# Two-layer transformer trunk with stick-breaking and softmax attention and SwiGLU

A Trainium2 kernel in Tile, and a series of changes to it. Each change is traced through the code, then its result is given.

The kernel runs two layers over 256 tokens of width 1024: two attention branches with gates, an output projection, a SwiGLU feed-forward and two layer norms. Weights arrive by SP DMA as 122 granules of [128, 1024] per layer; ScalarE copies each but the first two into a float32r hi part and VectorE subtracts to get the lo part, in two rings of 10304 columns, and `mm3` multiplies as three products on TensorE. Most of the work between matmuls is written as Python generators, called lines here. `weave.t` models TensorE time, `tick` (called in `mm3`) steps every line whose due time has passed, and `finish` steps only the lines given to it, so this model fixes the order in which instructions are written. The framework derives semaphores and slot waits from the tile accesses; `taken` hands the psB banks from one attention line to the next.

## The inputs

The reference program's inputs, by name, type and shape:

~~~text
x: float32 [1, 256, 1024]
w_in: float32 [2, 1024, 5120]
w_branch_sb: float32 [2, 512, 1024]
w_branch_moba: float32 [2, 512, 1024]
w_out: float32 [2, 1024, 1024]
ln_mix_g: float32 [2, 1024]
ln_mix_b: float32 [2, 1024]
w_ffn_gate: float32 [2, 1024, 2816]
w_ffn_up: float32 [2, 1024, 2816]
w_ffn_down: float32 [2, 2816, 1024]
ln_ffn_g: float32 [2, 1024]
ln_ffn_b: float32 [2, 1024]
~~~

## The kernel

This version passes the check below.

~~~python
from contextlib import ExitStack
import concourse.bass as bass
import concourse.tile as tile
from concourse import mybir
from concourse._compat import with_exitstack
F32 = mybir.dt.float32
F32R = mybir.dt.float32r
AF = mybir.ActivationFunctionType
OP = mybir.AluOpType
AX = mybir.AxisListType
PSUM = bass.MemoryType.PSUM
P = 128
DEPTH = 2
D = 1024
S = 256
KC = D // P
DH = 64
WIDTH = 512
NPAIR = 4
D_FF = 2816
NFC = D_FF // P
ROPE = 16
THETA = 500000.0
ALPHA = (2 * DEPTH) ** 0.25
EPS = 1e-5
NEG = -1e30
GCOLS = 1024
NG_LAYER = 122
EARLY = [*range(8), 8, 14, 9, 15, 20, 24, 21, 25, *range(10, 14), *range(16, 20), 22, 23, *range(26, 40)]
NACT = 12
NWIDE = 4
NTOK_FC = 4
class Weave:
    def __init__(self):
        self.t = self.act_t = self.dve_t = self.pool_t = 0.0
        self.sides = []
        self.busy = False
    def act(self, e, n, f, *args, **kw):
        f(*args, **kw)
        self.act_t = max(self.act_t, e) + n / 1200.0 + ACT_FIXED
        return self.act_t + HOP
    def dve(self, e, n, f, *args, **kw):
        f(*args, **kw)
        self.dve_t = max(self.dve_t, e) + n / 960.0 + DVE_FIXED
        return self.dve_t + HOP
    def pool(self, e, f, *args, **kw):
        f(*args, **kw)
        self.pool_t = max(self.pool_t, e) + 0.3
        return self.pool_t + HOP
    def add(self, gen, due=0.0, last=False):
        side = [gen, due]
        self.sides.insert(len(self.sides) if last or not self.sides else len(self.sides) - 1, side)
        return side
    def _step(self, side):
        self.busy = True
        try:
            side[1] = next(side[0])
        except StopIteration:
            self.sides.remove(side)
        self.busy = False
    def tick(self):
        if self.busy:
            return
        for side in list(self.sides):
            while side in self.sides and side[1] <= self.t:
                self._step(side)
    def start(self, gen):
        side = self.add(gen)
        if not self.busy:
            self._step(side)
        return side
    def finish(self, sides):
        left = [s for s in sides if s in self.sides]
        while left:
            side = min(left, key=lambda s: s[1])
            self._step(side)
            left = [s for s in left if s in self.sides]
class WeightStream:
    def __init__(self, nc, pool, w, total, weave, rings):
        self.nc, self.pool, self.w, self.total, self.weave = nc, pool, w, total, weave
        self.loaded, self.split = 0, NWHOLE
        self.done = -1
        self.current = 0
        self.rings = rings
        self._lay()
        self.dma_t = 1.7
        self.raw, self.parts, self.there, self.ready = {}, {}, {}, {}
    def _lay(self):
        self.place, self.after, there, c = [], [], [], 0
        for g in range(self.total):
            c += (shift(g % NG_LAYER) - c) % LINES
            if c + GCOLS > RING:
                c = shift(g % NG_LAYER)
            hit = [m for m, b in there if b < c + GCOLS and c < b + GCOLS]
            there = [(m, b) for m, b in there if m not in hit] + [(g, c)]
            self.place.append(c)
            self.after.append(max(hit, default=-1))
            c += GCOLS
    def _pieces(self, g):
        n = 2 if g < 4 else 1
        c = GCOLS // n
        return [slice(i * c, (i + 1) * c) for i in range(n)]
    def load(self, upto, between=lambda g, i: None):
        while self.loaded < min(upto, self.total):
            g = self.loaded
            t = self.pool.tile([P, GCOLS], F32, tag="raw", name=f"raw{g}", bufs=NRAW)
            for i, sl in enumerate(self._pieces(g)):
                self.nc.sync.dma_start(t[:, sl], self.w[place(g), :, sl])
                between(g, i)
            self.raw[g] = t
            self.dma_t = max(self.dma_t, self.ready.get(g - NRAW, 0.0) + 0.5) + 1.46
            self.there[g] = self.dma_t + 1.0
            self.loaded += 1
    def line(self):
        nc, weave = self.nc, self.weave
        while self.split < self.total:
            g = self.split
            ahead = g - self.current
            if self.after[g] > self.done:
                yield weave.t + 0.1
                continue
            if ahead >= LEAD and max(weave.dve_t, weave.act_t) > weave.t + BACKLOG:
                yield weave.t + 0.2
                continue
            self.load(g + NRAW)
            if ahead > 0:
                yield self.there[g]
            hi, lo = (ring[:, self.place[g]:self.place[g] + GCOLS] for ring in self.rings)
            t = self.raw.pop(g)
            n = GCOLS // len(self._pieces(g))
            for sl in self._pieces(g):
                e = weave.act(self.there[g], n, nc.scalar.copy, hi[:, sl], t[:, sl])
            if g - self.current > 0:
                yield e
            for sl in self._pieces(g):
                e = weave.dve(e, n, nc.vector.tensor_sub, lo[:, sl], t[:, sl], hi[:, sl].bitcast(F32))
            self.parts[g], self.ready[g] = (hi, lo), e
            self.split += 1
            self.load(g + 1 + NRAW)
    def used(self, g):
        self.done = max(self.done, g)
    def take(self, g):
        self.current = max(self.current, g)
        while self.split <= g:
            self.weave._step(self.side)
        self.weave.t = max(self.weave.t, self.ready[g])
        return self.parts[g]
LINES = 64
RING = 10 * GCOLS + LINES
NRAW = 6
NWHOLE = 2
X_AFTER = {(0, 1): ((1, 0), (0, 1)), (1, 1): ((1, 1), (0, 2)), (2, 1): ((1, 2),)}
NSPLIT = 10
HOLD = 8
N_WARM = 6
LEAD = 2
BACKLOG = 0.37
HOP = 0.21
ACT_FIXED = 0.08
DVE_FIXED = 0.06
MARGIN = 0.29
def place(g):
    l, r = divmod(g, NG_LAYER)
    return l * NG_LAYER + (EARLY[r] if r < len(EARLY) else r)
def shift(r):
    if 8 <= r < 16 or 24 <= r < 48 or 64 <= r < 100:
        return 16
    return 0
@with_exitstack
def hybrid_trunk_kernel(ctx: ExitStack, tc: tile.TileContext, w, xT_in, x_in, ln_in,
                        ident_in, mask_in, rope_in, out):
    nc = tc.nc
    big = ctx.enter_context(tc.tile_pool(name="big", bufs=1))
    wpool = ctx.enter_context(tc.tile_pool(name="wpool", bufs=1))
    acts = ctx.enter_context(tc.tile_pool(name="acts", bufs=NACT))
    const = ctx.enter_context(tc.tile_pool(name="const", bufs=1))
    work = ctx.enter_context(tc.tile_pool(name="work", bufs=1))
    small = ctx.enter_context(tc.tile_pool(name="small", bufs=2))
    psM = ctx.enter_context(tc.tile_pool(name="psM", bufs=2, space=PSUM))
    psC = ctx.enter_context(tc.tile_pool(name="psC", bufs=2, space=PSUM))
    psB = ctx.enter_context(tc.tile_pool(name="psB", bufs=2, space=PSUM))
    ctx.enter_context(tc.manual_schedule())
    def unit(name, shape, dt=F32):
        return acts.tile(shape, dt, tag="u4", name=name)
    def pair_tiles(name, shape):
        return tuple(unit(f"{name}_{n}", shape, F32R) for n in ("hi", "lo"))
    def small_work(name, shape):
        return work.tile(shape, F32, tag="T", name=name, bufs=3)
    def wide_work(name, dt=F32):
        return work.tile([P, 2, 384], dt, tag="A", name=name, bufs=NWIDE)
    def bankM(name, shape):
        return psM.tile(shape, F32, tag="M", name=name)
    def bankC(name, shape):
        return psC.tile(shape, F32, tag="C", name=name)
    taken = [False]
    def banksB(name):
        return psB.tile([P, 2, 512], F32, tag="B", name=name)
    def turnB():
        while taken[0]:
            yield weave.t + 0.1
        taken[0] = True
    few = big.tile([P, 32], F32, name="few")
    zero, mhalf = few[:, 0:1], few[:, 1:2]
    xT_hi = big.tile([P, KC, S], F32R, name="xT_hi")
    xT_lo = big.tile([P, KC, S], F32R, name="xT_lo")
    xs = [big.tile([P, D], F32, name=f"x{t}") for t in range(2)]
    whi = big.tile([P, RING], F32R, name="whi")
    rope = big.tile([P, 2, 2, ROPE], F32, name="rope")
    wlo = big.tile([P, RING], F32R, name="wlo")
    weave = Weave()
    ws = WeightStream(nc, wpool, w, DEPTH * NG_LAYER, weave, (whi, wlo))
    act, dve, pool = weave.act, weave.dve, weave.pool
    xT_raw = [unit(f"xT_raw{t}", [P, KC, P]) for t in range(2)]
    ident = const.tile([P, P], F32, name="ident")
    ends = const.tile([P, 384], F32, name="ends")
    mask = const.tile([P, 2, P], F32, name="mask")
    warm = small.tile([P, 1], F32, tag="nmu", name="warm")
    nc.gpsimd.memset(ends, 0.0)
    nc.gpsimd.memset(ends[:, P - 1::2 * P], 1.0)
    nc.vector.memset(zero, 0.0)
    nc.vector.memset(mhalf, -0.5)
    nc.scalar.activation(warm, zero, AF.Sigmoid)
    idle = unit("idle", [P, 512], F32R)
    nc.vector.memset(idle.bitcast(F32), 0.0)
    busy = bankC("busy", [P, 512])
    for i in range(N_WARM):
        nc.tensor.matmul(busy, idle[:, :P], idle, start=True, stop=True)
    def load_xT(t, ks):
        nc.sync.dma_start(xT_raw[t][:, ks, :], xT_in[:, t, ks, :])
    def split_xT(t, ks):
        n = (ks.stop - ks.start) * P
        hi = xT_hi[:, ks, t * P:(t + 1) * P]
        e = act(ws.dma_t, n, nc.scalar.copy, hi, xT_raw[t][:, ks, :])
        dve(e, n, nc.vector.tensor_sub, xT_lo[:, ks, t * P:(t + 1) * P], xT_raw[t][:, ks, :], hi.bitcast(F32))
    kcs = [slice(0, 2), slice(2, 4), slice(4, 8)]
    ws.side = weave.add(ws.line(), last=True)
    load_xT(0, kcs[0])
    def between(g, i):
        for t, k in X_AFTER.get((g, i), ()):
            load_xT(t, kcs[k])
    ws.load(4, between)
    for k in range(2):
        for t in range(2):
            split_xT(t, kcs[k])
    for k in range(4, KC, 2):
        split_xT(0, slice(k, k + 2))
        ws.take(k // 2)
        split_xT(1, slice(k, k + 2))
    weave.t = 4.5
    def late_loads():
        nc.sync.dma_start(ident, ident_in)
        nc.sync.dma_start(rope, rope_in)
        nc.sync.dma_start(mask, mask_in)
        yield 60.0
        for t in range(2):
            nc.sync.dma_start(xs[t], x_in[t * P:(t + 1) * P, :])
    weave.add(late_loads(), 12.0)
    def mm(o, a, b, start, stop):
        nc.tensor.matmul(o, a, b, start=start, stop=stop)
        n = 1
        for d in b.shape[1:]:
            n *= d
        weave.t += (max(n, 256) / 2400.0 + 0.002) * a.shape[0] / P
    def mm3(o, s_hi, s_lo, m_hi, m_lo, start, stop):
        mm(o, s_hi, m_hi, start, False)
        mm(o, s_hi, m_lo, False, False)
        mm(o, s_lo, m_hi, False, stop)
        weave.tick()
    def transpose(o, a):
        nc.tensor.transpose(o, a, ident)
        weave.t += 0.11
    def pe_after(e):
        weave.t = max(weave.t, e)
    def pe_done():
        return weave.t + HOP
    def split_line(hi, lo, src, n, e):
        e = act(e, n, nc.scalar.copy, hi, src)
        yield e
        return dve(e, n, nc.vector.tensor_sub, lo, src, hi.bitcast(F32))
    def split_to(hi, lo, src, n):
        return weave.start(split_line(hi, lo, src, n, pe_done()))
    def whole(o, g, t, first):
        raw = ws.raw[g].rearrange("p (k c) -> p k c", k=2)
        for k in range(2):
            nc.tensor.matmul(o, xT_raw[t][:, 2 * g + k, :], raw[:, k, :], start=first and k == 0, stop=False)
            weave.t += 4 * WIDTH / 2400.0
            weave.tick()
    def tok_major(o, g, t, first, last, k0):
        if g < NWHOLE:
            return whole(o, g, t, first)
        hi, lo = ws.take(g)
        hi = hi.rearrange("p (k c) -> p k c", k=2)
        lo = lo.rearrange("p (k c) -> p k c", k=2)
        for k in range(2):
            ts = slice(t * P, (t + 1) * P)
            mm3(o, xT_hi[:, k0 + k, ts], xT_lo[:, k0 + k, ts], hi[:, k, :], lo[:, k, :],
                first and k == 0, last and k == 1)
    def both_tokens(name, g0, put):
        acc = [banksB(f"{name}{t}")[:, 0, :] if g0 == 4 else bankM(f"{name}{t}", [P, WIDTH]) for t in range(2)]
        order = ((0, 0), (1, 0), (0, 1), (1, 1), (0, 2), (1, 2), (0, 3)) if g0 <= 4 else \
            ((0, 0), (0, 1), (0, 2), (1, 0), (1, 1), (0, 3), (1, 2))
        for t, k in order + ((1, 3),):
            tok_major(acc[t], g0 + k, t, k == 0, k == 3, 2 * k)
            if t == 1:
                ws.used(g0 + k)
            if k == 3:
                put(t, acc[t])
    def feat_major(o, g):
        hi, lo = ws.take(g)
        hi = hi.rearrange("p (k c) -> p k c", k=KC)
        lo = lo.rearrange("p (k c) -> p k c", k=KC)
        for k in range(KC):
            mm3(o, hi[:, k, :], lo[:, k, :], xT_hi[:, k, :], xT_lo[:, k, :], k == 0, k == KC - 1)
        ws.used(g)
    def token_out(o, g, t, s_hi, s_lo, first, last):
        hi, lo = ws.take(g)
        ts = slice(t * P, (t + 1) * P)
        for c0, ps in o:
            cs = slice(c0, c0 + ps.shape[-1])
            mm3(ps, s_hi[:, ts], s_lo[:, ts], hi[:, cs], lo[:, cs], first, last)
    ROWS = [slice(h * DH, (h + 1) * DH) for h in range(2)]
    def scaled_line(hi, lo, src, n, c, e):
        e = act(e, n, nc.scalar.activation, hi, src, AF.Copy, scale=c)
        yield e
        return dve(e, n, nc.vector.scalar_tensor_tensor, lo, src, c, hi.bitcast(F32), op0=OP.mult, op1=OP.subtract)
    def rope_line(name, ps, t, put):
        tmp = small_work(f"{name}_tok{t}", [P, 8, DH])
        e = act(pe_done(), WIDTH, nc.scalar.copy, tmp, ps.rearrange("p (h d) -> p h d", d=DH))
        yield e
        half = ROPE // 2
        a = small.tile([P, 8, ROPE], F32, tag="ra", name=f"{name}_ra{t}", bufs=1)
        b = small.tile([P, 8, ROPE], F32, tag="rb", name=f"{name}_rb{t}", bufs=1)
        cc = rope[:, t, 0, None, :].to_broadcast([P, 8, ROPE])
        s0 = rope[:, t, 1, None, :half].to_broadcast([P, 8, half])
        s1 = rope[:, t, 1, None, half:].to_broadcast([P, 8, half])
        mul = nc.vector.tensor_mul
        dve(e, P, mul, a, tmp[:, :, :ROPE], cc)
        dve(e, P // 2, mul, b[:, :, :half], tmp[:, :, half:ROPE], s0)
        dve(e, P // 2, mul, b[:, :, half:], tmp[:, :, :half], s1)
        e = dve(e, 2 * P, nc.vector.tensor_add, tmp[:, :, :ROPE], a, b)
        yield e + MARGIN
        tp = bankC(f"{name}_tp{t}", [P, NPAIR, P])
        flat = tmp.rearrange("p h d -> p (h d)")
        pe_after(e)
        for p in range(NPAIR):
            transpose(tp[:, p, :], flat[:, p * P:(p + 1) * P])
        yield pe_done()
        yield from put(tp, slice(t * P, (t + 1) * P), pe_done())
    PARTS = ((0, P), (P, 384))
    def scores(name, q, k, m, p0):
        ss = [banksB(f"{name}_s{j}") for j in range(2)]
        for j, s in enumerate(ss):
            for qs, ks in ((slice(0, P), slice(0, P)), (slice(P, S), slice(0, S))):
                for n, (a, b) in enumerate(((0, 0), (0, 1), (1, 0))):
                    for h, r in enumerate(ROWS):
                        mm(s[:, h, qs.start:qs.start + ks.stop], q[a][r, p0 + j, qs], k[b][r, p0 + j, ks],
                           n == 0, n == 2)
        e = pe_done()
        yield e
        ends_ = []
        for s in ss:
            diag = s.rearrange("p h (a c) -> p h a c", c=256)[:, :, :, :P]
            ends_.append(dve(e, 512, nc.vector.tensor_add, diag, diag,
                             mask[:, m, None, None, :].to_broadcast([P, 2, 2, P])))
        return ss, ends_
    def weighted(name, d, wts, v, oT, es, due=None):
        yield max(es) + MARGIN
        pTs = [banksB(f"{name}_pT{j}") for j in range(2)]
        pe_after(max(es))
        for pT, wt in zip(pTs, wts):
            for h in range(2):
                for c in range(3):
                    cs = slice(c * P, (c + 1) * P)
                    transpose(pT[:, h, cs], wt[:, h, cs])
        e = pe_done()
        yield e
        for j in range(2):
            parts = [wide_work(f"{name}_p{n}{j}", F32R) for n in ("hi", "lo")]
            e = yield from split_line(*parts, pTs[j][:, :, :384], 768, e)
            if j == 1:
                taken[0] = False
            weave.start(product_line(f"{name}_o{j}", 2 * d + j, parts, v, oT, e, due))
    def product_line(name, p, parts, v, oT, e, due):
        yield e + MARGIN
        while due is not None and len(due) < 2:
            yield weave.t + 0.1
        pe_after(e)
        o = bankC(name, [P, 2, S])
        for h in range(2):
            va, vb = (x[:, 2 * p + h].rearrange("p a c -> p (a c)") for x in v)
            for n, part in enumerate(parts):
                mm(o[:, h, :], va, part[:, h, :S], h == n == 0, False)
            for n, part in enumerate(parts):
                mm(o[:, h, P:], vb, part[:, h, S:], False, h == n == 1)
        e = pe_done()
        yield e
        if not oT:
            oT.extend(pair_tiles(name[:4] + "o", [P, NPAIR, S]))
        low = small_work(f"{name}_low", [P, 2, S])
        both = small_work(f"{name}_both", [P, S])
        e = act(e, 2 * S, nc.scalar.copy, low[:DH], o[DH:])
        yield e
        for h, r in enumerate(ROWS):
            e = dve(e, S, nc.vector.tensor_add, both[r], o[:DH, h, :], low[:DH, h, :])
        yield e
        yield from split_line(oT[0][:, p, :], oT[1][:, p, :], both, S, e)
    def sb_line(name, d, q, q_there, ps, v, oT, done):
        k = work.tile([P, 2, 2, S], F32R, tag="sbk", name=f"{name}k")
        k = [k[:, n] for n in range(2)]
        e = yield from split_line(*k, ps, WIDTH, pe_done())
        e = max(e, q_there[0])
        yield e + MARGIN
        yield from turnB()
        pe_after(e)
        ss, es = yield from scores(name, q, k, 0, 0)
        ws_, fs = [], []
        for s, e in zip(ss, es):
            yield e
            keep, beta = (wide_work(f"{name}_{n}{len(ws_)}") for n in ("keep", "beta"))
            e1 = act(e, 768, nc.scalar.activation, keep, s[:, :, :384], AF.Sigmoid, scale=-1.0)
            e2 = act(e, 768, nc.scalar.activation, beta, s[:, :, :384], AF.Sigmoid)
            e1 = weave.pool(e1, nc.gpsimd.memset, keep[:, :, P - 1::2 * P], 0.0)
            ws_.append((keep, beta))
            fs.append((e1, e2))
        done.append(name)
        es = []
        for (keep, beta), (e1, e2) in zip(ws_, fs):
            yield e1
            for h in range(2):
                back = keep[:, h, ::-1]
                dve(e1, 2 * 384, nc.vector.tensor_tensor_scan, back, back, ends[:, ::-1], 1.0, OP.mult, OP.add)
            w, nxt = (x.rearrange("p h c -> p (h c)") for x in (beta, keep))
            es.append(dve(e2, 768, nc.vector.tensor_mul, w[:, :767], w[:, :767], nxt[:, 1:]))
        yield from weighted(name, d, [beta for _, beta in ws_], v, oT, es)
    def mb_line(name, d, q, k, v, oT, before, done, scored):
        while len(before) < 2:
            yield weave.t + 0.1
        while len(scored) < d:
            yield weave.t + 0.1
        yield from turnB()
        scored.append(name)
        ss, es = yield from scores(name, q, k, 1, 2 * d)
        work_, fs = [], []
        for s, e in zip(ss, es):
            nmax = small.tile([P, 2, 2], F32, tag="nmax", name=f"{name}_nmax{len(fs)}")
            for n, (a, b) in enumerate(PARTS):
                e = dve(e, 2 * (b - a), nc.vector.tensor_reduce, nmax[:, :, n], s[:, :, a:b],
                        axis=AX.X, op=OP.max, negate=True)
            work_.append((s, nmax))
            fs.append(e)
        exs, es = [], []
        for (s, nmax), e in zip(work_, fs):
            yield e
            ssum = small.tile([P, 2, 2], F32, tag="ssum", name=f"{name}_ssum{len(es)}")
            ex = wide_work(f"{name}_e{len(es)}")
            for h in range(2):
                for n, (a, b) in enumerate(PARTS):
                    e = act(e, b - a + 300, nc.scalar.activation, ex[:, h, a:b], s[:, h, a:b], AF.Exp,
                            bias=nmax[:, h, n:n + 1], accum_out=ssum[:, h, n:n + 1])
            exs.append((ex, ssum))
            es.append(e)
        done.append(name)
        fs = []
        for (ex, ssum), e in zip(exs, es):
            yield e
            rec = small.tile([P, 2, 2], F32, tag="rec", name=f"{name}_rec{len(fs)}")
            e = dve(e, 32, nc.vector.reciprocal, rec, ssum)
            for n, (a, b) in enumerate(PARTS):
                e = dve(e, 2 * (b - a), nc.vector.tensor_mul, ex[:, :, a:b], ex[:, :, a:b],
                        rec[:, :, n:n + 1].to_broadcast([P, 2, b - a]))
            fs.append(e)
        yield from weighted(name, d, [ex for ex, _ in exs], v, oT, fs, scored)
    halves = [slice(h * 512, (h + 1) * 512) for h in range(2)]
    def residual(e, x, cs, ps, sum_out=None):
        return dve(e, cs.stop - cs.start, nc.vector.scalar_tensor_tensor, x[:, cs], x[:, cs], ALPHA, ps,
                   op0=OP.mult, op1=OP.add, accum_out=sum_out)
    def scale_shift(e, x, cols, sub, op, scale, g, b, e_scale):
        for c in cols:
            dve(e, c.stop - c.start, nc.vector.scalar_tensor_tensor, x[:, c], x[:, c], sub, g[:, c],
                op0=op, op1=OP.mult)
        for c in cols:
            e = dve(e_scale, c.stop - c.start, nc.vector.scalar_tensor_tensor, x[:, c], x[:, c], scale,
                    b[:, c], op0=OP.mult, op1=OP.add)
            yield c, e
    def norm_line(name, t, junk, gb):
        x = xs[t]
        st = small.tile([P, 2], F32, tag="st", name=f"{name}_st{t}")
        nmu = small.tile([P, 1], F32, tag="nmu", name=f"{name}_nmu{t}")
        ve = small.tile([P, 1], F32, tag="ve", name=f"{name}_ve{t}")
        e = pe_done()
        for h in range(2):
            e = residual(e, x, halves[h], junk[:, h, :], st[:, h:h + 1])
        e = dve(e, 16, nc.vector.tensor_scalar, nmu, st[:, 0:1], st[:, 1:2], -1.0 / D, op0=OP.add, op1=OP.mult)
        e2 = act(e, D + 100, nc.scalar.activation, junk, x.rearrange("p (h c) -> p h c", h=2), AF.Square,
                 bias=nmu, accum_out=ve)
        e2 = pool(e2, nc.gpsimd.tensor_scalar, ve, ve, 1.0 / D, EPS, op0=OP.mult, op1=OP.add)
        e2 = pool(e2, nc.gpsimd.tensor_tensor, ve, ve, mhalf, op=OP.pow)
        ends = [e for _, e in scale_shift(e, x, halves, nmu, OP.add, ve, *gb, e2)]
        for h in range(2):
            yield ends[h] + MARGIN
            tp = bankC(f"{name}_tp{t}{h}", [P, 4, P])
            pe_after(ends[h])
            for j in range(4):
                transpose(tp[:, j, :], x[:, (4 * h + j) * P:(4 * h + j + 1) * P])
            ks = slice(h * 4, (h + 1) * 4)
            ts = slice(t * P, (t + 1) * P)
            e = pe_done()
            yield e
            xT_ready[t] = yield from split_line(xT_hi[:, ks, ts], xT_lo[:, ks, ts], tp, 512, e)
    xT_ready = [0.0, 0.0]
    def last_norm(name, t, banks, gb, down):
        x = xs[t]
        st = small.tile([P, 3, 6], F32, tag="bn", name=f"{name}_bn{t}", bufs=1)
        mv = small.tile([P, 2], F32, tag="mv", name=f"{name}_mv{t}", bufs=1)
        ve = small.tile([P, 1], F32, tag="ve", name=f"{name}_ve{t}")
        cols = [slice(c0, c0 + ps.shape[-1]) for c0, ps in banks]
        if t == 0:
            down(banks)
        for i, (c0, ps) in enumerate(banks):
            if t == 1:
                down([(c0, ps)])
            residual(pe_done(), x, cols[i], ps)
            e = dve(0.0, cols[i].stop - c0, nc.vector.bn_stats, st[:, i, :], x[:, cols[i]])
        e = dve(e, 16, nc.vector.bn_aggr, mv, st[:, :len(banks), :])
        e2 = pool(e, nc.gpsimd.tensor_scalar, ve, mv[:, 1:2], EPS, None, op0=OP.add)
        e2 = pool(e2, nc.gpsimd.tensor_tensor, ve, ve, mhalf, op=OP.pow)
        for c, _ in scale_shift(e, x, cols, mv[:, 0:1], OP.subtract, ve, *gb, e2):
            nc.sync.dma_start(out[t * P:(t + 1) * P, c], x[:, c])
    def v_parts(name):
        return [unit(f"{name}{t}", [P, 2 * NPAIR, 2, DH], F32R) for t in range(2)]
    def split_v(v, ps):
        split_to(v[:, :, 0, :], v[:, :, 1, :], ps.rearrange("p (h c) -> p h c", c=DH), WIDTH)
    def load_gb(l, i):
        tiles = []
        for j in range(2):
            a = unit(f"ln{l}{i}{j}", [P, D])
            nc.sync.dma_start(a, ln_in[4 * l + 2 * i + j].partition_broadcast(P))
            tiles.append(a)
        return tiles
    norms = []
    for l in range(DEPTH):
        G = l * NG_LAYER
        L = f"l{l}"
        v_sb = v_parts(L + "vsb")
        q_mb = pair_tiles(f"{L}qmb", [P, NPAIR, S])
        def put_qmb(tp, ts, e):
            return scaled_line(*(q[:, :, ts] for q in q_mb), tp, WIDTH, 0.125, e)
        ropes = []
        def put_v(t, ps):
            split_v(v_sb[t], ps)
        def put_q(t, ps):
            ropes.append(weave.start(rope_line(L + "qmb", ps, t, put_qmb)))
        if l == 0:
            both_tokens(f"{L}pv", G, put_v)
            both_tokens(f"{L}pq", G + 4, put_q)
        else:
            for t in range(2):
                weave.finish(norms[:t + 1])
                pe_after(xT_ready[t])
                for j, put in enumerate((put_v, put_q)):
                    ps = bankM(f"{L}pvq{j}{t}", [P, WIDTH])
                    for i in range(4):
                        g = G + 4 * j + i
                        tok_major(ps, g, t, i == 0, i == 3, 2 * i)
                        if t == 1:
                            ws.used(g)
                    put(t, ps)
        sides, sigmoids, exps, gates, waiting = [], [], [], [], []
        o_sb, o_mb, scored = [], [], []
        def sb_pairs(d, g):
            q = work.tile([P, 2, 2, S], F32R, tag="sbq", name=f"{L}sbq{d}")
            q, there = [q[:, n] for n in range(2)], [0.0]
            def q_line(ps):
                there[0] = 1e9
                there[0] = yield from scaled_line(*q, ps, WIDTH, 0.125, pe_done())
            for n, name in enumerate("qk"):
                ps = bankM(f"{L}p{name}{d}", [P, 2, S])
                for j in range(2):
                    feat_major(ps[:, j, :], g + 2 * n + j)
                if n == 0:
                    first = weave.start(q_line(ps))
            weave.finish([first])
            sides.append(weave.start(sb_line(f"{L}sb{d}", d, q, there, ps, v_sb, o_sb, sigmoids)))
        def gate(c, g):
            if c % 2 == 0:
                gates.append(unit(f"{L}gate{c // 2}", [P, 2, 2, S]))
            ps = bankM(f"{L}pg{c}", [P, 2, S])
            for b in range(2):
                feat_major(ps[:, b, :], g + b)
            dst = gates[c // 2][:, c % 2]
            if len(exps) == 2:
                act(pe_done(), 512, nc.scalar.activation, dst, ps, AF.Sigmoid)
            else:
                act(pe_done(), 512, nc.scalar.copy, dst, ps)
                waiting.append(dst)
        sb_pairs(0, G + 8)
        sb_pairs(1, G + 12)
        k_mb = pair_tiles(f"{L}kmb", [P, NPAIR, S])
        def put_kmb(tp, ts, e):
            return split_line(*(k[:, :, ts] for k in k_mb), tp, WIDTH, e)
        both_tokens(f"{L}pk", G + 16, lambda t, ps: ropes.append(weave.start(rope_line(L + "kmb", ps, t, put_kmb))))
        v_mb = v_parts(L + "vmb")
        both_tokens(f"{L}pu", G + 20, lambda t, ps: split_v(v_mb[t], ps))
        gate(0, G + 24)
        weave.finish(ropes)
        for d in range(2):
            sides.append(weave.add(mb_line(f"{L}mb{d}", d, q_mb, k_mb, v_mb, o_mb, sigmoids, exps, scored)))
        for c in range(1, KC):
            gate(c, G + 24 + 2 * c)
        weave.finish(sides)
        for dst in waiting:
            act(0.0, 512, nc.scalar.activation, dst, dst, AF.Sigmoid)
        gb = load_gb(l, 0)
        m_t = [pair_tiles(f"{L}m{i}", [P, 4, S]) for i in range(2)]
        def m_parts(c):
            return m_t[c // 4][0][:, c % 4, :], m_t[c // 4][1][:, c % 4, :]
        for c in range(KC):
            g = G + 40 + c
            hi, lo = ws.take(g)
            hi = hi.rearrange("p (b k n) -> p b k n", b=2, k=4)
            lo = lo.rearrange("p (b k n) -> p b k n", b=2, k=4)
            ps = bankM(f"{L}pb{c}", [P, 2, S])
            for b, o in enumerate((o_sb, o_mb)):
                for k in range(4):
                    mm3(ps[:, b, :], hi[:, b, k, :], lo[:, b, k, :],
                        o[0][:, k, :], o[1][:, k, :], k == 0, k == 3)
            ws.used(g)
            mt = small_work(f"{L}mt{c}", [P, 2, S])
            dve(pe_done(), 512, nc.vector.tensor_mul, mt, gates[c // 2][:, c % 2], ps)
            e = dve(0.0, S, nc.vector.tensor_add, mt[:, 0, :], mt[:, 0, :], mt[:, 1, :])
            weave.add(split_line(*m_parts(c), mt[:, 0, :], S, e), e)
        norms = []
        for t in range(2):
            acc = banksB(f"{L}pw{t}")
            for c in range(KC):
                token_out([(512 * h, acc[:, h, :]) for h in range(2)], G + 48 + c, t, *m_parts(c), c == 0, c == KC - 1)
                if t == 1:
                    ws.used(G + 48 + c)
            norms.append(weave.start(norm_line(f"{L}a", t, acc, gb)))
        h_t = [pair_tiles(f"{L}h{i}", [P, 4, S]) for i in range((NFC + 3) // 4)]
        def h_parts(c):
            return h_t[c // 4][0][:, c % 4, :], h_t[c // 4][1][:, c % 4, :]
        def h_line(name, ps, j, t):
            sg = small_work(name, [P, 256])
            e = act(pe_done(), 256, nc.scalar.activation, sg, ps[:, :256], AF.Sigmoid)
            yield e
            dve(e, 256, nc.vector.tensor_mul, sg, sg, ps[:, :256])
            e = dve(e, 256, nc.vector.tensor_mul, sg, sg, ps[:, 256:])
            yield e + MARGIN
            tp = bankC(name + "T", [P, 2, P])
            pe_after(e)
            for i in range(2):
                transpose(tp[:, i, :], sg[:, i * P:(i + 1) * P])
            ts = slice(t * P, (t + 1) * P)
            e = pe_done()
            yield e
            yield from split_line(h_t[0][0][:, 2 * j:2 * j + 2, ts], h_t[0][1][:, 2 * j:2 * j + 2, ts], tp, 256, e)
        def swiglu_line(name, ps, hi, lo):
            sg = small_work(name, [P, S])
            e = act(pe_done(), S, nc.scalar.activation, sg, ps[:, 0, :], AF.Sigmoid)
            yield e
            dve(e, S, nc.vector.tensor_mul, sg, sg, ps[:, 0, :])
            e = dve(e, S, nc.vector.tensor_mul, sg, sg, ps[:, 1, :])
            yield e
            yield from split_line(hi, lo, sg, S, e)
        sides = []
        for t in range(2):
            weave.finish(norms[:t + 1])
            pe_after(xT_ready[t])
            for j in range(2):
                ps = bankM(f"{L}pft{t}{j}", [P, 512])
                for i in range(4):
                    g = G + 56 + 4 * j + i
                    tok_major(ps, g, t, i == 0, i == 3, 2 * i)
                    if t == 1:
                        ws.used(g)
                sides.append(weave.start(h_line(f"{L}sg{t}{j}", ps, j, t)))
        for c in range(NTOK_FC, NFC):
            ps = bankM(f"{L}pf{c}", [P, 2, S])
            for b in range(2):
                feat_major(ps[:, b, :], G + 56 + 2 * c + b)
            weave.start(swiglu_line(f"{L}sf{c}", ps, *h_parts(c)))
        weave.finish(sides)
        gb = load_gb(l, 1)
        acc = [banksB(f"{L}pd{t}") for t in range(2 if l < DEPTH - 1 else 1)]
        banks = [[(512 * h, a[:, h, :]) for h in range(2)] for a in acc]
        if l == DEPTH - 1:
            banks.append([(0, bankM(f"{L}pe0", [P, 512])), (512, bankM(f"{L}pe1", [P, 512])[:, :256]),
                          (768, bankC(f"{L}pe2", [P, 512])[:, :256])])
        g = G + 100
        for c in range(NFC - HOLD):
            for t in range(2):
                token_out(banks[t], g + c, t, *h_parts(c), c == 0, False)
            ws.used(g + c)
        norms = []
        for t in range(2):
            def down(part, t=t):
                for c in range(NFC - HOLD, NFC):
                    token_out(part, g + c, t, *h_parts(c), False, c == NFC - 1)
                    if t == 1:
                        ws.used(g + c)
            if l < DEPTH - 1:
                down(banks[t])
                norms.append(weave.start(norm_line(f"{L}b", t, acc[t], gb)))
            else:
                last_norm(f"{L}b", t, banks[t], gb, down)
        weave.finish(norms[:1])
def _granules(a, l):
    import numpy as np
    def blk(wt, k0, nk, c0, n):
        return wt[k0 * P:(k0 + nk) * P, c0:c0 + n].reshape(nk, P, n).transpose(1, 0, 2)
    w_in, w_o = a["w_in"][l], a["w_out"][l]
    w_br = (a["w_branch_sb"][l], a["w_branch_moba"][l])
    w_g, w_u, w_d = a["w_ffn_gate"][l], a["w_ffn_up"][l], a["w_ffn_down"][l]
    gr = []
    for c0 in (1024, 1536):
        gr += [blk(w_in, 2 * i, 2, c0, 512) for i in range(4)]
    qk = [[blk(w_in, 0, KC, c0 + p * P, P) for c0 in (0, 512)] for p in range(NPAIR)]
    k_mb, v_mb = ([blk(w_in, 2 * i, 2, c0, 512) for i in range(4)] for c0 in (2048, 2560))
    gate = [[blk(w_in, 0, KC, c0 + c * P, P) for c0 in (3072, 4096)] for c in range(KC)]
    for part in (qk[0], k_mb, qk[1], v_mb, qk[2], gate[0], qk[3], *gate[1:]):
        gr += part
    for c in range(KC):
        gr.append(np.stack([blk(wb, 0, 4, c * P, P) for wb in w_br], axis=1))
    gr += [blk(w_o, c, 1, 0, D) for c in range(KC)]
    for j in range(2):
        gr += [np.concatenate([blk(m, 2 * i, 2, j * 256, 256) for m in (w_g, w_u)], axis=2)
               for i in range(4)]
    for c in range(NTOK_FC, NFC):
        gr += [blk(m, 0, KC, c * P, P) for m in (w_g, w_u)]
    gr += [blk(w_d, c, 1, 0, D) for c in range(NFC)]
    assert len(gr) == NG_LAYER
    return [g.reshape(P, GCOLS) for g in gr]
def _constants():
    import numpy as np
    f = np.float32
    i = np.arange(P)
    ident = np.eye(P, dtype=f)
    sb = np.where(i[None, :] < i[:, None], f(0), f(NEG)).astype(f)
    mb = np.where(i[None, :] <= i[:, None], f(0), f(NEG)).astype(f)
    mask = np.stack([sb, mb], axis=1)
    inv_freq = f(THETA) ** (-np.arange(0, ROPE, 2, dtype=f) / f(ROPE))
    ang = np.arange(S, dtype=f)[:, None] * inv_freq[None, :]
    cos, sin = np.cos(ang), np.sin(ang)
    rope = np.stack([np.concatenate([cos, cos], 1), np.concatenate([-sin, sin], 1)], axis=1)
    rope = rope.reshape(2, P, 2, ROPE).transpose(1, 0, 2, 3)
    return ident, mask, rope.astype(f)
_OUTS = [((1, S, D), "float32")]
def kernel(**inputs):
    import numpy as _np
    import concourse.bacc as _bacc
    import concourse.tile as _tile
    from concourse import mybir as _mybir
    from concourse.bass_utils import run_bass_kernel_spmd as _run
    a = {n: _np.asarray(v) for n, v in inputs.items()}
    x = a["x"].reshape(S, D)
    ident, mask, rope = _constants()
    named = {
        "w": _np.stack([g for l in range(DEPTH) for g in _granules(a, l)]),
        "xT": x.reshape(2, P, KC, P).transpose(3, 0, 2, 1),
        "x": x,
        "ln": _np.stack([a[n][l] for l in range(DEPTH)
                         for n in ("ln_mix_g", "ln_mix_b", "ln_ffn_g", "ln_ffn_b")]),
        "ident": ident, "mask": mask, "rope": rope,
    }
    nc = _bacc.Bacc("TRN2", target_bir_lowering=False, num_devices=1)
    arrays, args = {}, []
    for name, v in named.items():
        v = _np.ascontiguousarray(v)
        arrays[f"in_{name}_dram"] = v
        args.append(nc.dram_tensor(f"in_{name}_dram", v.shape, _mybir.dt.from_np(v.dtype), kind="ExternalInput").ap())
    outs = []
    for i, (shape, dtype) in enumerate(_OUTS):
        dt = _mybir.dt.from_np(_np.dtype(dtype))
        outs.append(nc.dram_tensor(f"out_{i}_dram", shape, dt, kind="ExternalOutput").ap())
    with _tile.TileContext(nc) as tc:
        hybrid_trunk_kernel(tc, *args, outs[0].rearrange("b s d -> (b s) d"))
    r = _run(nc, [arrays], core_ids=[0])
    return r.results[0]["out_0_dram"]
~~~

## The check

Each version is built for the chip and then run in the instruction-level simulator with its race detector on. The run must end, and the outputs must be finite and agree with the reference within bounds. A version can fail by a data race (a PSUM bank conflict among them), a semaphore race, a deadlock, NaN or inf, wrong values, a read of memory that it has not written, or a refusal by the build. The simulator fills memory that was never written with NaN and refuses most reads of bytes that still belong to an earlier tile. Tile gives a tile its slot at its first write; tiles of one tag take their slots in the order in which the code first writes them, while other ready work may be reordered; a deadlock over slots is found when the kernel is built.

## Change 1, to the kernel above

This one passes the check and is taken as given; later changes start from it.

~~~diff
--- before.py
+++ after.py
@@ -28,7 +28,7 @@
 NG_LAYER = 122
 EARLY = [*range(8), 8, 14, 9, 15, 20, 24, 21, 25, *range(10, 14), *range(16, 20), 22, 23, *range(26, 40)]
 NACT = 12
-NWIDE = 4
+NWIDE = 2
 NTOK_FC = 4
 class Weave:
     def __init__(self):
@@ -187,12 +187,12 @@
     def small_work(name, shape):
         return work.tile(shape, F32, tag="T", name=name, bufs=3)
     def wide_work(name, dt=F32):
-        return work.tile([P, 2, 384], dt, tag="A", name=name, bufs=NWIDE)
+        return work.tile([P, 2, 2, 384], dt, tag="A", name=name, bufs=NWIDE)
     def bankM(name, shape):
         return psM.tile(shape, F32, tag="M", name=name)
     def bankC(name, shape):
         return psC.tile(shape, F32, tag="C", name=name)
-    taken = [False]
+    taken, busyC = [False], [0.0]
     def banksB(name):
         return psB.tile([P, 2, 512], F32, tag="B", name=name)
     def turnB():
@@ -375,8 +375,9 @@
         e = pe_done()
         yield e
         for j in range(2):
-            parts = [wide_work(f"{name}_p{n}{j}", F32R) for n in ("hi", "lo")]
-            e = yield from split_line(*parts, pTs[j][:, :, :384], 768, e)
+            parts = work.tile([P, 2, 6, P], F32R, tag="A", name=f"{name}_p{j}", bufs=NWIDE)
+            e = yield from split_line(parts[:, :, ::2], parts[:, :, 1::2],
+                                      pTs[j][:, :, :384].rearrange("p h (a c) -> p h a c", c=P), 768, e)
             if j == 1:
                 taken[0] = False
             weave.start(product_line(f"{name}_o{j}", 2 * d + j, parts, v, oT, e, due))
@@ -384,25 +385,32 @@
         yield e + MARGIN
         while due is not None and len(due) < 2:
             yield weave.t + 0.1
+        while busyC[0] > weave.t:
+            yield min(busyC[0], weave.t + 0.1)
+        busyC[0] = 1e9
         pe_after(e)
-        o = bankC(name, [P, 2, S])
-        for h in range(2):
+        os = [bankC(f"{name}{h}", [P, 2, 2, P]) for h in range(2)]
+        for h, o in enumerate(os):
+            o = o.rearrange("p a n c -> p (a n c)")
             va, vb = (x[:, 2 * p + h].rearrange("p a c -> p (a c)") for x in v)
-            for n, part in enumerate(parts):
-                mm(o[:, h, :], va, part[:, h, :S], h == n == 0, False)
-            for n, part in enumerate(parts):
-                mm(o[:, h, P:], vb, part[:, h, S:], False, h == n == 1)
+            mm(o, va, parts[:, h, :4].rearrange("p a c -> p (a c)"), True, False)
+            mm(o[:, S:], vb, parts[:, h, 4:].rearrange("p a c -> p (a c)"), False, True)
         e = pe_done()
         yield e
         if not oT:
             oT.extend(pair_tiles(name[:4] + "o", [P, NPAIR, S]))
-        low = small_work(f"{name}_low", [P, 2, S])
-        both = small_work(f"{name}_both", [P, S])
-        e = act(e, 2 * S, nc.scalar.copy, low[:DH], o[DH:])
+        low = small_work(f"{name}_low", [P, 2, 2, P])
+        both = small_work(f"{name}_both", [P, 2, P])
+        for h, o in enumerate(os):
+            e = act(e, S, nc.scalar.copy, low[:DH, h], o[DH:, :, 0, :])
         yield e
-        for h, r in enumerate(ROWS):
-            e = dve(e, S, nc.vector.tensor_add, both[r], o[:DH, h, :], low[:DH, h, :])
+        for h, o in enumerate(os):
+            dve(e, S, nc.vector.tensor_add, low[:DH, h], o[:DH, :, 1, :], low[:DH, h])
+        for h, o in enumerate(os):
+            e = dve(e, S, nc.vector.tensor_add, both[ROWS[h]], o[:DH, :, 0, :], low[:DH, h])
+        busyC[0] = e
         yield e
+        both = both.rearrange("p a c -> p (a c)")
         yield from split_line(oT[0][:, p, :], oT[1][:, p, :], both, S, e)
     def sb_line(name, d, q, q_there, ps, v, oT, done):
         k = work.tile([P, 2, 2, S], F32R, tag="sbk", name=f"{name}k")
@@ -416,7 +424,8 @@
         ws_, fs = [], []
         for s, e in zip(ss, es):
             yield e
-            keep, beta = (wide_work(f"{name}_{n}{len(ws_)}") for n in ("keep", "beta"))
+            two = wide_work(f"{name}_kb{len(ws_)}")
+            keep, beta = two[:, 0], two[:, 1]
             e1 = act(e, 768, nc.scalar.activation, keep, s[:, :, :384], AF.Sigmoid, scale=-1.0)
             e2 = act(e, 768, nc.scalar.activation, beta, s[:, :, :384], AF.Sigmoid)
             e1 = weave.pool(e1, nc.gpsimd.memset, keep[:, :, P - 1::2 * P], 0.0)
@@ -452,7 +461,7 @@
         for (s, nmax), e in zip(work_, fs):
             yield e
             ssum = small.tile([P, 2, 2], F32, tag="ssum", name=f"{name}_ssum{len(es)}")
-            ex = wide_work(f"{name}_e{len(es)}")
+            ex = wide_work(f"{name}_e{len(es)}")[:, 0]
             for h in range(2):
                 for n, (a, b) in enumerate(PARTS):
                     e = act(e, b - a + 300, nc.scalar.activation, ex[:, h, a:b], s[:, h, a:b], AF.Exp,
~~~

## Change 2, on top of change 1

~~~diff
--- before.py
+++ after.py
@@ -28,7 +28,7 @@
 NG_LAYER = 122
 EARLY = [*range(8), 8, 14, 9, 15, 20, 24, 21, 25, *range(10, 14), *range(16, 20), 22, 23, *range(26, 40)]
 NACT = 12
-NWIDE = 2
+NWIDE = 4
 NTOK_FC = 4
 class Weave:
     def __init__(self):
~~~

The change raises NWIDE from two to four, so tag "A" of the work pool gets four slots of the doubled tile size. Two things are to be checked: whether all pools together, with four "A" slots of [P, 2, 2, 384], fit the usable SBUF of a partition, and whether each "A" slot's earlier tile is fully read before the slot's next first write.

`wide_work` asks for [P, 2, 2, 384] in four bytes, 6 KiB per partition, so four slots of tag "A" take 24 KiB. In the same pool, tag "T" has three slots of 2 KiB, and `sbk` and `sbq` have 4 KiB each: `work` needs 6 + 24 + 8 = 38 KiB.

Four pools are opened before it. `big` holds `xT_hi` and `xT_lo` (8 KiB each), two `xs` of 4 KiB, two rings of 10304 × 4 B = 40.25 KiB, and `few` with `rope`: 104.875 KiB. `wpool` holds six raw tiles, 24 KiB; `acts` twelve of 4 KiB, 48 KiB; `const` 3 KiB. That is 179.875 KiB. The Trainium skill's SBUF page gives about 208 KiB usable per partition, which leaves some 28 KiB.

The slot order raises no objection: with four slots instead of two, a first write waits on an older tile, read by earlier transposes or `product_line` matmuls. It is never reached, because 38 KiB do not fit in 28 and the `work` pool cannot be placed.

Verdict: the build refuses it.

Result: the version was refused by the build.

~~~text
ValueError: Not enough space for pool "work" with 38 kb per partition, max_allocated=0 in MemoryType.SB. There was 27.96875 kb per partition left
  Pool allocated at kernel.py:177
  line 786, in kernel: hybrid_trunk_kernel(tc, *args, outs[0].rearrange("b s d -> (b s) d"))
~~~

## Change 3, on top of change 1

~~~diff
--- before.py
+++ after.py
@@ -84,7 +84,7 @@
         self.rings = rings
         self._lay()
         self.dma_t = 1.7
-        self.raw, self.parts, self.there, self.ready = {}, {}, {}, {}
+        self.raw, self.parts, self.there, self.ready, self.dma = {}, {}, {}, {}, {}
     def _lay(self):
         self.place, self.after, there, c = [], [], [], 0
         for g in range(self.total):
@@ -143,12 +143,15 @@
         self.current = max(self.current, g)
         while self.split <= g:
             self.weave._step(self.side)
+        while g in self.dma and g not in self.ready:
+            self.weave._step(self.dma[g])
         self.weave.t = max(self.weave.t, self.ready[g])
         return self.parts[g]
 LINES = 64
 RING = 10 * GCOLS + LINES
 NRAW = 6
 NWHOLE = 2
+BY_DMA = (18, 27, 35, 43)
 X_AFTER = {(0, 1): ((1, 0), (0, 1)), (1, 1): ((1, 1), (0, 2)), (2, 1): ((1, 2),)}
 NSPLIT = 10
 HOLD = 8
@@ -191,8 +194,18 @@
     def bankM(name, shape):
         return psM.tile(shape, F32, tag="M", name=name)
     def bankC(name, shape):
+        held.append(weave.t)
         return psC.tile(shape, F32, tag="C", name=name)
-    taken, busyC = [False], [0.0]
+    taken, held = [False], [0.0, 0.0]
+    def turnC(n=1):
+        while max(held[-2:][:n]) > weave.t:
+            yield weave.t + 0.1
+    def holdC(n=1):
+        held[-n:] = [1e9] * n
+        return range(len(held) - n, len(held))
+    def freeC(own, e):
+        for i in own:
+            held[i] = e
     def banksB(name):
         return psB.tile([P, 2, 512], F32, tag="B", name=name)
     def turnB():
@@ -339,13 +352,16 @@
         dve(e, P // 2, mul, b[:, :, half:], tmp[:, :, :half], s1)
         e = dve(e, 2 * P, nc.vector.tensor_add, tmp[:, :, :ROPE], a, b)
         yield e + MARGIN
+        yield from turnC()
         tp = bankC(f"{name}_tp{t}", [P, NPAIR, P])
+        own = holdC()
         flat = tmp.rearrange("p h d -> p (h d)")
         pe_after(e)
         for p in range(NPAIR):
             transpose(tp[:, p, :], flat[:, p * P:(p + 1) * P])
         yield pe_done()
-        yield from put(tp, slice(t * P, (t + 1) * P), pe_done())
+        e = yield from put(tp, slice(t * P, (t + 1) * P), pe_done())
+        freeC(own, e)
     PARTS = ((0, P), (P, 384))
     def scores(name, q, k, m, p0):
         ss = [banksB(f"{name}_s{j}") for j in range(2)]
@@ -385,11 +401,10 @@
         yield e + MARGIN
         while due is not None and len(due) < 2:
             yield weave.t + 0.1
-        while busyC[0] > weave.t:
-            yield min(busyC[0], weave.t + 0.1)
-        busyC[0] = 1e9
+        yield from turnC(2)
         pe_after(e)
         os = [bankC(f"{name}{h}", [P, 2, 2, P]) for h in range(2)]
+        own = holdC(2)
         for h, o in enumerate(os):
             o = o.rearrange("p a n c -> p (a n c)")
             va, vb = (x[:, 2 * p + h].rearrange("p a c -> p (a c)") for x in v)
@@ -408,7 +423,7 @@
             dve(e, S, nc.vector.tensor_add, low[:DH, h], o[:DH, :, 1, :], low[:DH, h])
         for h, o in enumerate(os):
             e = dve(e, S, nc.vector.tensor_add, both[ROWS[h]], o[:DH, :, 0, :], low[:DH, h])
-        busyC[0] = e
+        freeC(own, e)
         yield e
         both = both.rearrange("p a c -> p (a c)")
         yield from split_line(oT[0][:, p, :], oT[1][:, p, :], both, S, e)
~~~

The change replaces busyC with a held list over psC banks, makes rope_line take turns too, and adds a BY_DMA tuple and a dma dictionary. Two things are to be checked: whether every turnC wait can end while weave.finish(ropes) steps only the rope lines, and whether the held entries that turnC reads match the banks the next bankC tiles will occupy.

`finish` steps only its own lines and does not move `weave.t` itself, so a rope line still polling in `turnC` there could spin without end. The last rope line starts at the end of the `pk` call of `both_tokens`. Behind it come `pu`, 48 matmuls of 0.215 µs, and `gate(0)`, 48 of 0.109 µs: 15.5 µs with a `tick` after every third. The line's own steps add up to about 4 µs. A holder, rope or product, has only timed yields between `holdC` and `freeC`, a few µs. All rope lines have therefore left `weave.sides` when `weave.finish(ropes)` is reached.

psC has two slots, and each `bankC` call appends one entry, so `held[-2]` belongs to the bank the next tile takes. `turnC()` reads that entry and `turnC(2)` both. No yield separates `turnC`, `bankC` and `holdC`, and `freeC` writes by absolute index. Tiles of `norm_line` and `h_line` merely append `weave.t`; slot waits order those banks. `BY_DMA` is never read, and `self.dma` stays empty.

Verdict: it passes the check.

Result: the version passed the check.

## Change 4, on top of change 1

~~~diff
--- before.py
+++ after.py
@@ -386,7 +386,7 @@
         while due is not None and len(due) < 2:
             yield weave.t + 0.1
         while busyC[0] > weave.t:
-            yield min(busyC[0], weave.t + 0.1)
+            yield busyC[0]
         busyC[0] = 1e9
         pe_after(e)
         os = [bankC(f"{name}{h}", [P, 2, 2, P]) for h in range(2)]
~~~

The change makes a product_line that finds the psC banks busy yield busyC[0] itself as its next due time, without the cap of weave.t + 0.1. Two things are to be checked: whether a line that yields while busyC[0] holds 1e9 is still resumed by tick, and whether o_sb and o_mb are fully written before the branch matmuls read them.

`product_line` sets `busyC[0] = 1e9`, issues its matmuls, and yields twice, before and after the copies into `low`, until `busyC[0] = e`. A second `product_line` stepped in between now yields 1e9 as its due time. `tick` steps a line only while `side[1] <= self.t`, which never gets there, and `finish(sides)` is given only `sb_line` and `mb_line` entries. Such a line is never resumed.

The two products of one line come due 2.0 µs apart (0.72 on ScalarE, 0.86 on VectorE, two `HOP`). The mark stands 0.65 + 0.59 + 0.63 = 1.87 µs on a free ScalarE (the matmuls, the two copies, three `HOP`); one weight copy of 0.93 µs ahead of the copies makes it 2.80. `ws.line()` feeds such copies all through this phase, so a second stick-breaking product meets the mark. Its `split_line` into `oT[0][:, p, :]` is never issued.

The branch loop at `c` 0 reads `o[0][:, k, :]` of `o_sb` for all four `k`, including the pair never written. The products of the first `mb_line`, held back by `len(due)`, can park likewise, but `o_mb` is read after `o_sb`.

Verdict: it reads memory that it has not written, or goes out of bounds.

Result: the version read memory that it had not written, or went out of bounds.

~~~text
RuntimeError: Attempt to read data for sbuf tensor l0sbo_hi_694 (id: 70) accessed memory that's uninitialized
~~~
